# A change to a kernel

A Trainium2 kernel in raw Bass. Each change is traced through the code before it is run; then its result is given, and at the end why.

## The inputs

From the reference program:

~~~python
D_MODEL = 1024
BATCH = 1
SEQ = 256
DEPTH = 2
N_MIXERS = 2
N_A = (DEPTH + N_MIXERS - 1) // N_MIXERS
N_B = DEPTH // N_MIXERS
RWKV_HEAD = 64
RWKV_HEADS = D_MODEL // RWKV_HEAD
D_DECAY_LORA = max(32, int(round(1.8 * D_MODEL ** 0.5 / 32)) * 32)
D_AAA_LORA = max(32, int(round(1.8 * D_MODEL ** 0.5 / 32)) * 32)
D_MV_LORA = max(32, int(round(1.3 * D_MODEL ** 0.5 / 32)) * 32)
D_GATE_LORA = max(32, int(round(0.6 * D_MODEL ** 0.8 / 32)) * 32)
GN_EPS = RWKV_HEAD * 1e-5
ATT_HEADS = 16
ATT_HEAD_DIM = D_MODEL // ATT_HEADS
KV_LATENT = 128
IDX_HEADS = 8
IDX_DIM = 64
TOPK_MAX = 256
TOPK_DIV = 4
Q_BLOCK = 128
DSA_PROJ = ATT_HEADS * ATT_HEAD_DIM + KV_LATENT + IDX_HEADS * IDX_DIM + IDX_DIM + IDX_HEADS
REL_BUCKETS = 32
REL_MAX_DIST = 128
FFN_HIDDEN = -(-8 * D_MODEL // (3 * 256)) * 256
DEEPNORM_ALPHA = (2 * DEPTH) ** 0.25
DEEPNORM_BETA = (8 * DEPTH) ** -0.25
LN_EPS = 1e-5
DEPTH_2 = 4
N_MIXERS_2 = 3
N_FOX_LAYERS = (DEPTH_2 + 2) // 3
def setup_inputs(seed=0):
    out = dict(first_inputs(seed))
    for name, value in second_inputs(seed + 1).items():
        if name != "x":
            out[name + "_2"] = value
    return out
def setup_inputs(seed=0):
    import zlib
    import numpy as np
    out = dict(_drawn_inputs(seed))
    spreads = {}
    factors = {'rwkv_w1': 5.678,
     'rwkv_w2': 6.048,
     'rwkv_a1': 2.706,
     'rwkv_a2': 2.688,
     'rwkv_k_k': 5.525,
     'rwkv_k_a': 3.451,
     'rwkv_lnx_g': 4.338,
     'rwkv_lnx_b': 4.184,
     'dsa_kv_norm': 6.44,
     'fox_q_gain_2': 8.0,
     'fox_k_gain_2': 8.0,
     'gla_o_gain_2': 4.555,
     'gdn_o_gain_2': 5.702}
    for name, (base, spread) in spreads.items():
        noise = np.random.default_rng([zlib.crc32(name.encode()), seed]).standard_normal(out[name].shape)
        drawn = base * np.exp(spread * noise) if base else spread * noise
        out[name] = jnp.asarray(drawn.astype(out[name].dtype))
    for name, factor in factors.items():
        out[name] = (out[name] * factor).astype(out[name].dtype)
    return out
~~~

## The kernel

This version passes the check below. Parts that the changes do not touch are left out, as marked.

~~~python
from contextlib import ExitStack, contextmanager
import numpy as np
import concourse.bass as bass
from concourse import mybir
F32 = mybir.dt.float32
F32R = mybir.dt.float32r
U32 = mybir.dt.uint32
ALU = mybir.AluOpType
ACT = mybir.ActivationFunctionType
AX_X = mybir.AxisListType.X
P = 128
T = 256
NT = T // P
D = 1024
KD = D // P
COLS = 512
KG = 4
NRAW = 3
NSPL = 3
# ... lines 20 to 24 left out
def constants():
# ... lines 26 to 39 left out
    for i in range(NT):
        parts.append((f"causal{i}", np.where(key <= P * i + s, 0.0, NEG)))
    parts.append(("strict", np.where(t < s, 0.0, NEG)))
    parts.append(("incl_t", np.where(s <= t, 0.0, NEG)))
    parts.append(("gram_mask", np.concatenate([s < t, s <= t, s < t, s <= t], 1)))
    for n in range(7):
        low = ((s >> (n + 1)) == (t >> (n + 1))) & ((s >> n) & 1 == 1) & ((t >> n) & 1 == 0)
        parts.append((f"low{n}", low))
    for n in range(7):
        low = ((s >> (n + 1)) == (t >> (n + 1))) & ((s >> n) & 1 == 1) & ((t >> n) & 1 == 0)
        parts.append((f"up{n}", low.T))
    parts.append(("half0", s < mid))
    parts.append(("half1", s >= mid))
    parts.append(("mhalf", np.full((P, 32), -0.5)))
# ... lines 54 to 57 left out
    parts.append(("buckets", np.arange(P)[:, None] == bucket[None, :]))
    where, at = {}, 0
# ... lines 60 to 63 left out
class Core:
    def __init__(self, nc, a, ctx):
        self.nc, self.a, self.ctx = nc, a, ctx
        self.names = 0
        _, self.where = constants()
        ncon = sum(w for _, w in self.where.values())
# ... lines 70 to 75 stand in the diff
        self.gates = self.fixed("gates", [P, D])
        self.condz = self.fixed("condz", [P, KD, 32])
        self.modc = self.fixed("modc", [P, 2, 6 * KD])
        self.raw = self.fixed("w_raw", [P, NRAW, KG, COLS])
        self.s0 = self.at
        top = end // 32 * 32
        size = NSPL * KG * COLS * 4
        self.lo_at, self.hi_at = top - size, top - 2 * size
        self.htl_at = self.hi_at - 8192
# ... lines 85 to 89 left out
        self.hi_done = ctx.enter_context(nc.semaphore("w_hi_done"))
        self.lo_done = ctx.enter_context(nc.semaphore("w_lo_done"))
        self.used = ctx.enter_context(nc.semaphore("w_split_used"))
# ... lines 93 to 101 stand in the diff
        t = self.nc.alloc_sbuf_tensor_at(name, shape, dt, offset=self.at)
        self.at += -(-n // 32) * 32
        return t
    def place(self, name, shape, offset, dt=F32):
        n = int(np.prod(shape[1:])) * 4
        assert offset + n <= 229344, (name, offset, n)
# ... lines 108 to 115 stand in the diff
                self.place("act_lo", [P, n, T], hi + n * T * 4, F32R))
    def c(self, name, rows=P):
        at, w = self.where[name]
        return self.con[0:rows, at:at + w]
    def plan(self, name, w, blocks, direct=False):
        ktot = w.shape[0] // P
        job = []
        for cols in blocks:
# ... lines 124 to 126 left out
            for k0 in range(0, ktot, KG):
                nk = min(KG, ktot - k0)
                g = len(self.chunks)
                kind = sum(c["direct"] == direct for c in self.chunks)
                self.chunks.append(dict(g=g, slot=g % NRAW, direct=direct, idx=kind, k0=k0, nk=nk,
                                        width=width, w=w, cols=cols))
                blk.append(self.chunks[-1])
            job.append(blk)
        self.jobs.setdefault(name, []).extend(job)
    def landed(self, c):
        return 16 * sum(len(d["cols"]) for d in self.chunks[:c["g"] + 1] if d["slot"] == c["slot"])
    def issue(self, sp, upto):
        upto = min(upto, len(self.chunks))
        while self.issued < upto:
            c = self.chunks[self.issued]
            if c["g"] >= NRAW:
                old = self.chunks[c["g"] - NRAW]
                sp.wait_ge(self.direct if old["direct"] else self.lo_done, old["idx"] + 1)
                if not old["direct"]:
                    sp.wait_ge(self.hi_done, old["idx"] + 1)
            at = 0
            for c0, n in c["cols"]:
                src = c["w"][c["k0"] * P:(c["k0"] + c["nk"]) * P, c0:c0 + n].rearrange("(k p) n -> p k n", p=P)
# ... lines 150 to 156 stand in the diff
            act.wait_ge(self.used, c["idx"] - NSPL + 1)
# ... lines 158 to 163 stand in the diff
            dve.wait_ge(self.used, c["idx"] - NSPL + 1)
        self.nc.vector.tensor_tensor(lo[:, s, 0:c["nk"], 0:c["width"]], self.raw[:, c["slot"], 0:c["nk"], 0:c["width"]],
                                     hi[:, s, 0:c["nk"], 0:c["width"]].bitcast(F32), ALU.subtract).then_inc(self.lo_done, 1)
    def mm_block(self, pe, blk, hi, lo, xh, xl, out, ready=None):
        nc = self.nc
        for c in blk:
# ... lines 170 to 172 left out
            s, w = c["idx"] % NSPL, c["width"]
            for t in range(NT):
                for j in range(c["nk"]):
# ... lines 176 to 179 left out
                    nc.tensor.matmul(out(t)[:, 0:w], xh[:, k, tok], hi[:, s, j, 0:w], start=first, stop=False)
                    nc.tensor.matmul(out(t)[:, 0:w], xh[:, k, tok], lo[:, s, j, 0:w], start=False, stop=False)
                    r = nc.tensor.matmul(out(t)[:, 0:w], xl[:, k, tok], hi[:, s, j, 0:w], start=False, stop=last)
# ... lines 183 to 211 left out
SH1, SC1, GT1, SH2, SC2, GT2 = range(6)
def stage_init(core, early):
# ... lines 214 to 216 left out
    with core.stage("init") as (block, sem):
# ... lines 218 to 235 left out
        def _(pe):
            pe.wait_ge(sem("ident"), 16)
            pe.wait_ge(sem("rows"), 16 * 7)
            for i, n in enumerate((88, P, 96)):
# ... lines 240 to 242 left out
        def _(act):
            act.wait_ge(sem("turned"), 1)
            for i, n in enumerate((88, P, 96)):
# ... lines 246 to 255 left out
class Ada:
    def __init__(self, core, at, items, banks):
        self.core, self.items, self.banks = core, items, banks
        self.part = [core.place("ada_part", [P, COLS], at + 2048 * i) for i in range(2)]
    def pe_sums(self, pe, sem, n):
        core, ps = self.core, self.core.ps
# ... lines 262 to 264 left out
        for c in core.jobs[f"ada{l}"][b]:
            pe.wait_ge(core.wsem[c["slot"]], core.landed(c))
            for j in range(c["nk"]):
                k = c["k0"] + j
                r = core.nc.tensor.matmul(ps[32 * j:32 * j + 32, self.banks[0], :], core.condz[:, k, :],
                                          core.raw[:, c["slot"], j, :], start=(k < KG), stop=(k >= KG))
            r.then_inc(core.direct, 1)
    def pe_turn(self, pe, sem, n):
        core, ps = self.core, self.core.ps
# ... lines 274 to 280 left out
    def act_part(self, act, sem, n):
        core = self.core
        l, b = self.items[n]
        act.wait_ge(core.direct, core.jobs[f"ada{l}"][b][-1]["idx"] + 1)
# ... lines 285 to 287 left out
    def dve_cols(self, dve, sem, n):
        core = self.core
# ... lines 290 to 293 left out
        core.nc.vector.scalar_tensor_tensor(core.modc[:, l, nb * b:nb * b + nb], core.ps[:, self.banks[1], 0:nb], one,
                                            core.cols[:, ADA_B + 48 * l + nb * b:ADA_B + 48 * l + nb * b + nb],
                                            ALU.add, ALU.add).then_inc(sem("ada_cols"), 1)
# ... lines 297 to 338 left out
class Source:
    def __init__(self, core, kind, at, src=None, scale=None, ln=None, mod=None):
        self.core, self.kind, self.src, self.scale, self.ln, self.mod = core, kind, src, scale, ln, mod
        self.hi, self.lo = core.act_pair()
# ... lines 343 to 357 left out
    def pool(self, pool, sem):
        nc, core = self.core.nc, self.core
# ... lines 360 to 363 left out
        if self.kind == "ln":
# ... lines 365 to 368 left out
            for t in range(NT):
                pool.wait_ge(sem("xg"), t + 1)
                nc.gpsimd.tensor_tensor(core.x[:, t, :], core.x[:, t, :], self.gb[:, 1, :], ALU.add).then_inc(sem("xgb"), 1)
    def dve_norm(self, dve, sem):
        nc, core = self.core.nc, self.core
        if self.kind == "ln":
# ... lines 375 to 380 left out
            for t in range(NT):
                dve.wait_ge(sem("mv"), t + 1)
                nc.vector.tensor_scalar(self.ve[:, t:t + 1], self.mv[:, t, 1:2], LN_EPS, None, ALU.add).then_inc(sem("ve"), 1)
# ... lines 384 to 389 left out
            nc.vector.tensor_tensor(self.bs, self.sc, column(core, ml, sh), ALU.add).then_inc(sem("gs"), 1)
# ... lines 391 to 393 left out
        elif self.kind == "rms":
            for t in range(NT):
                dve.wait_ge(sem("ss"), t + 1)
                nc.vector.tensor_scalar(self.ve[:, t:t + 1], self.ss[:, t:t + 1], 1.0 / D, RMS_EPS, ALU.mult, ALU.add).then_inc(sem("ve"), 1)
    def act_squares(self, act, sem):
        nc, core = self.core.nc, self.core
# ... lines 400 to 404 left out
        nc, core = self.core.nc, self.core
# ... lines 406 to 411 left out
    def pe(self, pe, sem):
        nc, core, ps = self.core.nc, self.core, self.core.ps
        frm = {"plain": self.src, "rms": core.x, "ln": self.xn if self.kind == "ln" else None}[self.kind]
# ... lines 415 to 422 left out
    def act_hi(self, act, sem, b):
# ... lines 424 to 426 left out
        if self.kind == "plain":
            nc.scalar.copy(self.hi[:, 2 * b:2 * b + 2, :], frm).then_inc(sem("xhi"), 2)
            return
        for j in range(2):
            k = 2 * b + j
            if self.kind == "ln":
                r = nc.scalar.activation(self.hi[:, k, :], frm[:, j, :], ACT.Identity, scale=self.gs[:, k:k + 1], bias=self.bs[:, k:k + 1])
            else:
                r = nc.scalar.activation(self.hi[:, k, :], frm[:, j, :], ACT.Copy, scale=self.scale[:, k:k + 1])
            r.then_inc(sem("xhi"), 1)
    def dve_lo(self, dve, sem, b):
# ... lines 438 to 441 left out
        if self.kind == "plain":
            nc.vector.tensor_tensor(self.lo[:, two, :], frm, self.hi[:, two, :].bitcast(F32), ALU.subtract).then_inc(sem("xlo"), 2)
        elif self.kind == "rms":
            for j in range(2):
                k = 2 * b + j
                nc.vector.scalar_tensor_tensor(self.lo[:, k, :], frm[:, j, :], self.scale[:, k:k + 1], self.hi[:, k, :].bitcast(F32),
                                               ALU.mult, ALU.subtract).then_inc(sem("xlo"), 1)
        else:
            for j in range(2):
                k = 2 * b + j
                nc.vector.tensor_scalar(self.full[:, k, :], frm[:, j, :], self.gs[:, k:k + 1], self.bs[:, k:k + 1],
                                        ALU.mult, ALU.add).then_inc(sem("xfull"), 1)
            dve.wait_ge(sem("xfull"), 2 * b + 2)
            nc.vector.tensor_tensor(self.lo[:, two, :], self.full[:, two, :], self.hi[:, two, :].bitcast(F32), ALU.subtract).then_inc(sem("xlo"), 2)
# ... lines 456 to 466 left out
    def dve_lead(self, dve, sem, split):
# ... lines 468 to 471 left out
            self.dve_lo(dve, sem, b)
            if b == 1:
                split(1)
# ... lines 475 to 481 stand in the diff
    made = isinstance(src, Source)
    xh, xl = (src.hi, src.lo) if made else src
    chunks = [c for blk in job for c in blk]
    hi, lo = core.split_rings()
    ends = {blk[-1]["idx"]: n for n, blk in enumerate(job)}
    with core.stage(name) as (block, sem):
        def steady(eng, who, split, lead):
            due, done = [], 0
            if lead is not None:
                lead(lambda m: split(chunks[m]))
                done = 3
            def take(n):
                if on == who:
                    eng.wait_ge(core.used, job[n][-1]["idx"] + 1)
# ... lines 496 to 502 stand in the diff
                    split(c)
                if c["idx"] in ends:
                    due.append(ends[c["idx"]])
# ... lines 506 to 508 left out
        def _(sp):
            if made:
                src.sync(sp, sem)
            if ("sync", 0) in side:
                side["sync", 0](sp, sem)
            core.issue(sp, chunks[-1]["g"] + 1 + NRAW)
        @block.tensor
        def _(pe):
            if made:
                src.pe(pe, sem)
            for n, blk in enumerate(job):
                if n >= 2:
                    pe.wait_ge(sem("taken"), per_block * (n - 1))
                core.mm_block(pe, blk, hi, lo, xh, xl, lambda t: core.ps[:, 2 * (n % 2) + t, :],
                              src.ready(pe, sem) if made and n == 0 else None)
                if ("pe", n) in side:
                    side["pe", n](pe, sem)
        @block.scalar
        def _(act):
            steady(act, "act", lambda c: core.split_hi(act, hi, c),
                   (lambda split: src.act_lead(act, sem, split)) if made else None)
        @block.vector
        def _(dve):
            steady(dve, "dve", lambda c: core.split_lo(dve, hi, lo, c),
                   (lambda split: src.dve_lead(dve, sem, split)) if made else None)
        if made or ("pool", 0) in side:
            @block.gpsimd
            def _(pool):
                if made:
                    src.pool(pool, sem)
                if ("pool", 0) in side:
                    side["pool", 0](pool, sem)
def copy_out(core, dst, src):
    def evac(act, n, out, sem):
        if src.kind == "rms":
            act.wait_ge(sem("rstd"), 1)
        for t in range(NT):
            scale = src.rs[:, t:t + 1] if src.kind == "rms" else 1.0
            core.nc.scalar.activation(dst(n, t), out(t), ACT.Copy, scale=scale).then_inc(sem("taken"), 1)
    return evac
def residual_out(core, gated, at):
    nc = core.nc
    tmp = core.place("gy", [P, D // COLS, NT, COLS], at) if gated else None
    def evac(dve, n, out, sem):
        cols = slice(n * COLS, n * COLS + COLS)
        if gated:
            dve.wait_ge(sem("gates"), n + 1)
        for t in range(NT):
            if not gated:
                nc.vector.tensor_tensor(core.x[:, t, cols], core.x[:, t, cols], out(t), ALU.add).then_inc(sem("taken"), 1)
            else:
                nc.vector.tensor_tensor(tmp[:, n, t, :], out(t), core.gates[:, cols], ALU.mult).then_inc(sem("taken"), 1)
        if gated:
            dve.wait_ge(sem("taken"), n * NT + NT)
            nc.vector.scalar_tensor_tensor(core.x[:, :, cols], core.x[:, :, cols], ALPHA, tmp[:, n, :, :],
                                           ALU.mult, ALU.add).then_inc(sem("res"), 1)
    return evac
def gate_sides(core, l, part):
    nc, ps = core.nc, core.ps
    cols = column(core, l, part)
    def spread(pe, sem):
        for h in range(2):
            for j in range(4):
                k = 4 * h + j
                r = nc.tensor.matmul(ps[:, 4 + h, j * P:j * P + P], cols[:, k:k + 1].broadcast_to([P, P]), core.c("ident"), start=True, stop=True)
            r.then_inc(sem("spread"), 1)
    def copied(act, sem):
        for h in range(2):
            act.wait_ge(sem("spread"), h + 1)
            nc.scalar.copy(core.gates[:, h * COLS:h * COLS + COLS], ps[:, 4 + h, :]).then_inc(sem("gates"), 1)
    return {("pe", 0): spread, ("act", 0): copied}
def stage_ln(core, name, l, i):
# ... lines 581 to 587 left out
    with core.stage(name) as (block, sem):
# ... lines 589 to 597 left out
        def _(dve):
# ... lines 599 to 601 left out
            for t in range(NT):
# ... lines 603 to 605 left out
                nc.vector.tensor_scalar(ve[:, t:t + 1], mv[:, t, 1:2], LN_EPS, None, ALU.add).then_inc(sem("ve"), 1)
# ... lines 607 to 609 left out
                nc.vector.tensor_scalar(xc[:, t, :], core.x[:, t, :], mv[:, t, 0:1], rs[:, t:t + 1],
                                        ALU.subtract, ALU.mult).then_inc(sem("xc"), 1)
            dve.wait_ge(sem("xc"), 2)
# ... lines 613 to 619 stand in the diff
    hi, lo = core.split_rings()
    act_s = core.place("ffn_s", [P, 2, NT, T], at)
    h_s = core.place("ffn_h", [P, 2, NT, T], at + 4096)
    nb = len(job)
    with core.stage(f"ffn_in{l}") as (block, sem):
        @block.sync
        def _(sp):
            src.sync(sp, sem)
            core.issue(sp, chunks[-1]["g"] + 1 + NRAW)
# ... lines 629 to 641 left out
        def _(pe):
            src.pe(pe, sem)
            for n, blk in enumerate(job):
                if n >= 2:
                    pe.wait_ge(sem("h"), NT * (n - 1))
                core.mm_block(pe, blk, hi, lo, src.hi, src.lo, lambda t: ps[:, 2 * (n % 2) + t, :], src.ready(pe, sem) if n == 0 else None)
# ... lines 648 to 651 left out
        def _(act):
# ... lines 653 to 658 left out
            def high(n):
                act.wait_ge(sem("hturn"), n + 1)
                nc.scalar.copy(gh[:, 2 * n:2 * n + 2, :], ps[:, 4 + n % 2, :].rearrange("p (k t) -> p k t", t=T)).then_inc(sem("ghi"), 1)
            src.act_lead(act, sem, lambda m: core.split_hi(act, hi, chunks[m]))
            for m, c in enumerate(chunks):
                if m >= 3:
                    core.split_hi(act, hi, c)
                if m >= 3 and m % 2 == 1:
# ... lines 667 to 674 stand in the diff
            def up(n):
                for t in range(NT):
                    dve.wait_ge(sem("silu"), NT * n + t + 1)
# ... lines 678 to 681 left out
            def low(n):
                dve.wait_ge(sem("ghi"), n + 1)
                nc.vector.tensor_tensor(gl[:, 2 * n:2 * n + 2, :], ps[:, 4 + n % 2, :].rearrange("p (k t) -> p k t", t=T),
                                        gh[:, 2 * n:2 * n + 2, :].bitcast(F32), ALU.subtract).then_inc(sem("glo"), 1)
            src.dve_lead(dve, sem, lambda m: core.split_lo(dve, hi, lo, chunks[m]))
            for m, c in enumerate(chunks):
                if m >= 3:
                    core.split_lo(dve, hi, lo, c)
                if m >= 3 and m % 2 == 1:
# ... lines 691 to 706 stand in the diff
    with core.stage("store") as (block, sem):
        @block.sync
        def _(sp):
# ... lines 710 to 713 left out
class RwkvMemory:
    def __init__(self, core):
        o = core.s0
        self.r, self.k, self.v, self.lw, self.a, self.g = (
            core.place(n, [P, NT, D], o + 8192 * i) for i, n in enumerate(("r", "k", "v", "lw", "a", "g")))
        self.free = o + 6 * 8192
def mix(core, dve, sem, m, dx, h, xs):
    for k in range(KD):
        mu = core.cols[:, MU + m * KD + k:MU + m * KD + k + 1]
        core.nc.vector.scalar_tensor_tensor(xs[:, k, :], dx[:, k, :], mu, h[:, k, :], ALU.mult, ALU.add).then_inc(sem("xs"), 1)
def stage_rwkv_in(core, m, h, dx, xs, low_w):
# ... lines 725 to 727 left out
    chunks = [c for blk in job for c in blk]
    per = len(chunks) // 3
    used = lambda n: chunks[n]["idx"] + 1
    hi, lo = core.split_rings()
    xh, xl = core.act_pair()
    part = [slice(q * KG, q * KG + KG) for q in range(2)]
    with core.stage("rwkv_in") as (block, sem):
        def steps(split, taken, operand, mixed):
            for n in range(len(chunks) + NSPL):
                if n % per == 0 and n < len(chunks):
# ... lines 738 to 741 left out
                if n > per and n < len(chunks) and n % per in (1, 2):
                    operand(n // per, n % per - 1)
                if n >= NSPL + 1 and (n - NSPL) % 2 == 1:
                    taken((n - NSPL) // 2)
                if n < len(chunks):
                    split(chunks[n])
        @block.sync
        def _(sp):
# ... lines 750 to 753 left out
            core.issue(sp, chunks[-1]["g"] + 1 + NRAW)
            sp.wait_ge(sem("low_w"), 48)
        @block.tensor
        def _(pe):
            for n, blk in enumerate(job):
                if n >= 2:
                    pe.wait_ge(sem("taken"), NT * (n - 1))
                ready = (lambda k: pe.wait_ge(sem("xlo"), n // 2 * 2 + k // KG)) if n % 2 == 0 else None
                core.mm_block(pe, blk, hi, lo, xh, xl, lambda t: ps[:, 2 * (n % 2) + t, :], ready)
        @block.scalar
        def _(act):
            def operand(i, q):
                act.wait_ge(sem("xs"), KD * i + KG * q + KG)
# ... lines 767 to 769 left out
            def taken(n):
                act.wait_ge(core.used, used(2 * n + 1))
                for t in range(NT):
                    dst = (m.r, m.k, m.v)[n // 2][:, t, n % 2 * COLS:n % 2 * COLS + COLS]
                    nc.scalar.copy(dst, ps[:, 2 * (n % 2) + t, :]).then_inc(sem("taken"), 1)
            steps(lambda c: core.split_hi(act, hi, c), taken, operand, lambda i: None)
        @block.vector
        def _(dve):
# ... lines 778 to 790 left out
            steps(lambda c: core.split_lo(dve, hi, lo, c), lambda n: None, operand, mixed)
            mixed(3)
def stage_rwkv_lora(core, m, w, h, dx, xs, low_w, at):
# ... lines 794 to 807 left out
    with core.stage("rwkv_lora") as (block, sem):
        @block.sync
        def _(sp):
            def load(dst, src):
                sp.dma_start(dst, src).then_inc(sem("weights"), 16)
# ... lines 813 to 869 left out
        def _(act):
# ... lines 871 to 877 left out
            for u in range(12):
                i, t, c = u // 4, u // 2 % 2, u % 2
                act.wait_ge(sem("up"), u + 1)
                dst = (m.a, m.lw, m.g)[i][:, t, c * COLS:c * COLS + COLS]
                nc.scalar.activation(dst, ps[:, 4 + u % 4, :], ACT.Copy if i == 2 else ACT.Sigmoid).then_inc(sem("up_out"), 1)
# ... lines 883 to 941 left out
    def __init__(self, core, at, upper=False):
        self.core, self.ps, self.upper = core, core.ps, upper
# ... lines 944 to 990 left out
        nc, core = self.core.nc, self.core
# ... lines 992 to 1169 left out
def finish_step(core, m, w, dve, sem, t, i, made):
# ... lines 1171 to 1180 left out
    elif i == 2:
        r = v.tensor_tensor(by_head(Y), by_head(Y), bc_in(mean, 64), ALU.add)
# ... lines 1183 to 1186 left out
    elif i == 5:
        r = v.tensor_scalar(var, var, 1.0 / 64, GN_EPS, ALU.mult, ALU.add)
# ... lines 1189 to 1195 left out
    elif i == 8:
        r = v.tensor_tensor(Y, Y, rows[:, 1, :], ALU.add)
    elif i == 9:
        if not made:
            dve.wait_ge(sem("bonus"), 1)
        r = v.tensor_tensor(Y, Y, w["bv"][:, t, :], ALU.add)
# ... lines 1202 to 1217 left out
def rwkv(core, later):
# ... lines 1219 to 1242 left out
    at = m.free
# ... lines 1244 to 1247 left out
    at = part
# ... lines 1249 to 1262 left out
    w["fin"] = core.place("fin", [P, D], fin_at)
    for t in range(NT):
        half = len(later) // 2
# ... lines 1266 to 1272 stand in the diff
TOPK = 64
DSA_N = D + LAT + IH * 64 + 64 + IH
# ... lines 1275 to 1290 left out
        src = bass.AP(tensor=a["bias_rows"].tensor, offset=0, ap=[[1, P], [2 * T, AH], [1, T]])
# ... lines 1292 to 1310 left out
def stage_dsa_prepare(core, w):
# ... lines 1312 to 1315 left out
    with core.stage("dsa_prepare") as (block, sem):
# ... lines 1317 to 1359 left out
        def _(dve):
            dve.wait_ge(sem("ss"), 2)
            nc.vector.tensor_scalar(st[:, 2:4], st[:, 0:2], 1.0 / LAT, RMS_EPS, ALU.mult, ALU.add).then_inc(sem("ms"), 1)
# ... lines 1363 to 1370 left out
def stage_dsa_select(core, w):
    nc, ps = core.nc, core.ps
    score, relu, work, top, sel = w["score"], w["relu"], w["work"], w["top"], w["sel"]
    with core.stage("dsa_select") as (block, sem):
# ... lines 1375 to 1405 left out
        def _(dve):
            link = Link(dve, sem("dve"))
            for t in range(NT):
                nk = P * (t + 1)
                for h in range(IH):
# ... lines 1411 to 1415 left out
                    nc.vector.scalar_tensor_tensor(score[:, t, 0:nk], relu[:, n % 4, 0:nk], w["wi"][:, t, h:h + 1], other,
                                                   ALU.mult, ALU.add).then_inc(sem("sum"), 1)
# ... lines 1418 to 1426 left out
def stage_dsa_attend(core, w):
# ... lines 1428 to 1430 left out
    with core.stage("dsa_attend") as (block, sem):
# ... lines 1432 to 1470 left out
        def _(pool):
            for n, (t, g) in enumerate(units):
# ... lines 1473 to 1475 left out
                nc.gpsimd.tensor_tensor(bm[:, n % 2, :, 0:nk], w["bias"][:, 4 * g:4 * g + 4, T - nk:T],
                                        bc_out(w["sel"][:, t, 0:nk], 4), ALU.add).then_inc(sem("bm"), 1)
        @block.vector
        def _(dve):
            def top(n):
# ... lines 1481 to 1486 left out
                for j in range(4):
                    nc.vector.tensor_tensor_reduce(out=lg[:, n % 2, j, 0:nk],
                                                   in0=ps[:, 2 * (n % 2) + j // 2, (j % 2) * T:(j % 2) * T + nk],
                                                   in1=bm[:, n % 2, j, 0:nk], scale=1.0, scalar=-3.0e38,
                                                   op0=ALU.add, op1=ALU.max, accum_out=mx[:, 4 * n + j:4 * n + j + 1]).then_inc(sem("max"), 1)
# ... lines 1492 to 1503 left out
            for n, (t, g) in enumerate(units):
# ... lines 1505 to 1531 left out
def dsa(core):
    at = core.s0
# ... lines 1534 to 1546 left out
    src = Source(core, "ln", at, ln=(0, 1), mod=(1, SH1, SC1))
    stage_project(core, "dsa_in", src,
                  copy_out(core, lambda b, t: w["proj"][:, t, b * COLS:min(b * COLS + COLS, DSA_N)], src), "act", side=bias_sides(core, w))
    at = keep
# ... lines 1551 to 1559 left out
    at = part
    for name, shape in (("lg", [P, 2, 4, T]), ("bm", [P, 2, 4, T]), ("mx", [P, 64]), ("sm", [P, 64]), ("pt", [P, NT, 4, P]),
                        ("ol", [P, 4, P])):
# ... lines 1563 to 1569 stand in the diff
    nc, a, ps = core.nc, core.a, core.ps
    st, sq, gains, fb, lf, tmp = w["st"], w["sq"], w["gains"], w["fb"], w["lf"], w["tmp"]
    by_head = lambda x: x[:, :, :].rearrange("p i (h j) -> p (i h) j", j=P)
# ... lines 1573 to 1575 left out
    side = {}
    def on(eng, n):
        def add(fn):
            side[eng, n] = fn
        return add
    @on("sync", 0)
# ... lines 1582 to 1585 left out
    @on("dve", 1)
    def _(dve, sem):
        dve.wait_ge(sem("fb"), 16)
        dve.wait_ge(sem("taken"), NT)
        nc.vector.tensor_tensor(lf[:, :, :], w["f"][:, :, :], bc_out(fb[:, :], NT), ALU.add).then_inc(sem("f"), 1)
# ... lines 1591 to 1596 left out
    @on("act", 1)
# ... lines 1598 to 1602 left out
    @on("dve", 2)
# ... lines 1604 to 1607 left out
    @on("pe", 1)
# ... lines 1609 to 1622 left out
    def sums(s):
        def fn(dve, sem):
# ... lines 1625 to 1627 left out
            nc.vector.tensor_scalar(st[:, 32 + 16 * s:48 + 16 * s], st[:, 16 * s:16 * s + 16], 1.0 / P, RMS_EPS, ALU.mult, ALU.add).then_inc(sem("ms"), 1)
        return fn
    @on("pool", 0)
# ... lines 1631 to 1661 left out
    for s in range(2):
        side["act", 2 + 2 * s] = squares(s)
        side["dve", 3 + 2 * s] = sums(s)
        side["dve", 4 + 2 * s] = norm(s)
        side["pe", 5 + 2 * s] = turn(s)
        side["act", 5 + 2 * s] = turned(s)
    return side
def stage_fox_attend(core, w, i):
# ... lines 1670 to 1673 left out
    with core.stage(f"fox{i}_attend") as (block, sem):
# ... lines 1675 to 1701 left out
        def _(pe):
            pe.wait_ge(sem("ntri"), 2)
            logits(pe, 0)
            for n, (t, g) in enumerate(units):
# ... lines 1706 to 1718 left out
        def _(dve):
            nc.vector.tensor_copy(w["ntri"][:, 0:P], core.c("neg_tri")).then_inc(sem("ntri"), 1)
            nc.vector.memset(w["ntri"][:, P:T], -1.0).then_inc(sem("ntri"), 1)
            def top(n):
# ... lines 1723 to 1727 left out
                for j in range(4):
                    nc.vector.tensor_tensor_reduce(out=lg[:, n % 2, j, 0:nk],
                                                   in0=ps[:, 2 * (n % 2) + j // 2, (j % 2) * T:(j % 2) * T + nk],
                                                   in1=core.c(f"causal{t}")[:, 0:nk], scale=1.0, scalar=-3.0e38,
                                                   op0=ALU.add, op1=ALU.max, accum_out=mx[:, 4 * n + j:4 * n + j + 1]).then_inc(sem("max"), 1)
# ... lines 1733 to 1748 left out
            for n, (t, g) in enumerate(units):
# ... lines 1750 to 1759 left out
        def _(act):
            nc.scalar.activation(w["z"][:, :, :], w["z"][:, :, :], ACT.Silu).then_inc(sem("z"), 1)
            for n, (t, g) in enumerate(units):
# ... lines 1763 to 1768 left out
def fox(core, layer, i):
    at = core.s0
# ... lines 1771 to 1779 left out
    def dst(b, t):
# ... lines 1781 to 1783 left out
    def dst(b, t):
# ... lines 1785 to 1788 left out
                        ("grow", [2, P]), ("ntri", [P, T]), ("qt", [P, KD, T]), ("kt", [P, KD, T])):
        put(name, shape)
# ... lines 1791 to 1801 stand in the diff
def gla_sides(core, w, i):
    nc, a, ps = core.nc, core.a, core.ps
    q, k, gl, la, tmp = w["q"], w["k"], w["gl"], w["la"], w["tmp"]
    ep, en, qt, kt, glt, up = w["ep"], w["en"], w["qt"], w["kt"], w["glt"], w["up"]
    side = {}
    def on(eng, n):
        def add(fn):
            side[eng, n] = fn
        return add
    @on("sync", 0)
# ... lines 1812 to 1814 left out
    @on("dve", 0)
    def _(dve, sem):
        nc.vector.memset(gl[:, :, 16:17], 1.0).then_inc(sem("one"), 1)
    @on("pe", 1)
    def _(pe, sem):
        pe.wait_ge(sem("one"), 1)
        pe.wait_ge(sem("taken"), NT)
        for t in range(NT):
            r = nc.tensor.transpose(ps[0:17, 4, t * P:t * P + P], gl[:, t, :], core.c("ident"))
        r.then_inc(sem("glt_mm"), 1)
    @on("act", 1)
# ... lines 1826 to 1828 left out
    @on("pe", 2)
# ... lines 1830 to 1834 left out
    @on("dve", 2)
# ... lines 1836 to 1842 left out
    @on("act", 3)
# ... lines 1844 to 1850 left out
    @on("dve", 3)
# ... lines 1852 to 1855 left out
    @on("pe", 4)
# ... lines 1857 to 1864 left out
    @on("act", 4)
# ... lines 1866 to 1872 left out
    @on("dve", 4)
# ... lines 1874 to 1879 left out
    @on("pe", 5)
# ... lines 1881 to 1889 left out
    @on("act", 5)
# ... lines 1891 to 1894 left out
    return side
def stage_gla_tiles(core, w, i):
# ... lines 1897 to 1899 left out
    with core.stage(f"gla{i}_tiles") as (block, sem):
# ... lines 1901 to 1916 left out
                pe.wait_ge(sem("at"), t + 1)
# ... lines 1918 to 1939 left out
        def _(dve):
# ... lines 1941 to 1946 left out
                                          ps[:, t, :].rearrange("p (h t) -> p h t", t=P)).then_inc(sem("at"), 1)
# ... lines 1948 to 1954 left out
            nc.vector.tensor_scalar(st[:, 8:16], st[:, 0:8], 1.0 / LV, RMS_EPS, ALU.mult, ALU.add).then_inc(sem("ms"), 1)
# ... lines 1956 to 1961 left out
def gla(core, layer, i):
    at = core.s0
# ... lines 1964 to 1972 left out
    put("gl", [P, NT, 17])
    put("o", [P, NT, D])
    def dst(b, t):
# ... lines 1976 to 1979 left out
        return w["gl"][:, t, 0:16]
    def dst(b, t):
        if b == 0:
            return w["gl"][:, t, 0:16]
# ... lines 1984 to 1986 left out
    for name, shape in (("glt", [17, T]), ("up", [17, COLS]), ("la", [P, NT, COLS]), ("tmp", [P, NT, COLS]), ("ep", [P, NT, COLS]),
                        ("en", [P, NT, COLS]), ("across", [P, LH]), ("qt", [P, LH, T]), ("kt", [P, LH, T])):
        put(name, shape)
# ... lines 1990 to 2001 stand in the diff
GDN_N = CONV_N + VH * P + 2 * VH
CK = CONV_N // P
def gdn_sides(core, w, i):
    nc, ps = core.nc, core.ps
    u, ut, acc = w["u"], w["ut"], w["acc"]
    side = {}
# ... lines 2008 to 2023 left out
    def conv(dve, sem, c):
# ... lines 2025 to 2029 left out
        for j in range(4):
            for k in range(4):
# ... lines 2032 to 2036 left out
                else:
                    dve.wait_ge(sem("taps"), 12 * c + 4 * (j - 1) + k + 1)
                    r = nc.vector.scalar_tensor_tensor(acc[:, c % 2, k, :], ut[:, c % 2, k, j:j + T], tap, acc[:, c % 2, k, :], ALU.mult, ALU.add)
# ... lines 2040 to 2066 left out
    for c in range(5):
        side["pe", c + 2] = step("pe", c, turn, (back,))
        side["act", c + 2] = step("act", c, turned, (silu, backed))
        if c < 4:
            side["dve", c + 2] = lambda dve, sem, c=c: conv(dve, sem, c)
    return side
def stage_gdn_prepare(core, w, i):
# ... lines 2074 to 2076 left out
    with core.stage(f"gdn{i}_prepare") as (block, sem):
# ... lines 2078 to 2103 left out
        def _(dve):
            link = Link(dve, sem("dve"))
            dve.wait_ge(sem("vec"), 32)
            link(nc.vector.tensor_tensor(sc[:, 0, :, :], ab[:, :, 0:VH], bc_out(vec[:, 1, :], NT), ALU.add))
# ... lines 2108 to 2112 left out
            nc.vector.tensor_scalar(st[:, 16:32], st[:, 0:16], RMS_EPS, None, ALU.add).then_inc(sem("ss"), 1)
# ... lines 2114 to 2133 left out
                r = nc.tensor.matmul(ps[:, 7, 16 + 8 * t:24 + 8 * t], core.c("after"), g[:, t, :], start=True, stop=True)
# ... lines 2135 to 2169 left out
def stage_gdn_tile(core, w, i, t):
# ... lines 2171 to 2174 left out
    with core.stage(f"gdn{i}_tile{t}") as (block, sem):
# ... lines 2176 to 2263 left out
        def _(dve):
            for c in range(4):
                dve.wait_ge(sem("diff"), c + 1)
                dst, mask = (dec, "strict") if c < 2 else (dect, "incl_t")
                nc.vector.tensor_tensor(dst[:, 4 * (c % 2):4 * (c % 2) + 4, :], heads(ps[:, 2 + c, :]), bc_out(core.c(mask), 4),
                                        ALU.add).then_inc(sem("masked"), 1)
# ... lines 2270 to 2280 left out
            def pause(n):
# ... lines 2282 to 2284 left out
                if t and n in (0, 2):
                    dve.wait_ge(sem("from_state"), n // 2 + 1)
                    dst, scale = ((rhs, w["begc"]), (qs, w["egc"]))[n // 2]
                    for c in range(2):
                        hs = slice(4 * c, 4 * c + 4)
                        nc.vector.tensor_tensor(dst[:, hs, :], heads(ps[:, c, :]), bc_in(scale[:, t, hs], P), ALU.mult).then_inc(sem("ks"), 1)
# ... lines 2291 to 2299 left out
            for c in range(2):
# ... lines 2301 to 2304 left out
                else:
                    nc.vector.tensor_tensor(out, heads(ps[:, 6 + c, :]), qs[:, hs, :], ALU.add).then_inc(sem("o"), 1)
# ... lines 2307 to 2319 left out
def gdn(core, layer, i):
    at = core.s0
# ... lines 2322 to 2330 left out
    def dst(b, t):
# ... lines 2332 to 2336 left out
    def dst(b, t):
# ... lines 2338 to 2350 left out
    src = Source(core, "rms", at, scale=core.cols[:, NORM_W + layer * KD:NORM_W + layer * KD + KD])
    stage_project(core, f"gdn_in{i}", src, copy_out(core, dst, src), "act", side=gdn_sides(core, w, i))
    at = part
# ... lines 2354 to 2360 left out
        put(name, shape)
    w["inv"] = Inverse(core, at, upper=True)
    assert at + 12288 <= core.s2
# ... lines 2364 to 2370 stand in the diff
    b = blocks(n)
    return b[-1:] + b[:-1]
def plan_mod(core, items):
    for l, b in items:
        core.plan(f"ada{l}", core.a["ada_w"][l], [(b * COLS, COLS)], direct=True)
def plan_weights(core, first, later):
# ... lines 2377 to 2379 left out
    on = core.on
    for l in range(2):
        if on(f"mix{l}") and l == 0:
            for i, n in enumerate("rkv"):
                core.plan(f"rwkv_{n}", a["rwkv_w_rkv"][0, i], blocks(D))
            plan_mod(core, later)
            core.plan("rwkv_out", a["rwkv_w_out"][0], blocks(D))
        elif on(f"mix{l}"):
            core.plan("dsa_in", a["dsa_w_in"][0], blocks(DSA_N))
            core.plan("dsa_out", a["dsa_w_out"][0], blocks(D))
        if on(f"ffn{l}"):
            core.plan(f"ffn_in{l}", a["ffn_w_in"][l], ffn_cols)
            core.plan(f"ffn_out{l}", a["ffn_w_out"][l], blocks(D))
    for layer in range(4):
        if on(f"sec{layer}"):
# ... lines 2395 to 2398 left out
def program(nc, a, only=None):
    with ExitStack() as ctx:
        core = Core(nc, a, ctx)
        core.on = lambda what: only is None or what in only.split("+")
        mod = [(l, n) for l in range(2) for n in range(6 * D // COLS)]
        wanted = [(l, n) for l, n in mod if core.on(f"mix{l}") or core.on(f"ffn{l}")]
        if core.on("mix0"):
            first, later = mod[0:2 * D // COLS], mod[2 * D // COLS:]
        else:
            first, later = wanted, []
        plan_weights(core, first, later)
# ... lines 2410 to 2412 left out
        if core.on("mix0"):
            rwkv(core, later)
        if core.on("ffn0"):
            ffn(core, 0)
        if core.on("mix1"):
            dsa(core)
        if core.on("ffn1"):
            ffn(core, 1)
            stage_ln(core, "ln11", 1, 1)
        for layer in range(4):
            if core.on(f"sec{layer}"):
# ... lines 2424 to 2448 left out
~~~

## The check

Each version is built for the chip and then run in the instruction-level simulator with its race detector on. The run must end, and the outputs must be finite and agree with the reference within bounds. A version can fail by a data race, a semaphore race, a deadlock, NaN or inf, wrong values, a read of memory that it has not written, or a refusal by the build. The simulator fills memory that was never written with NaN and refuses most reads of bytes that still belong to an earlier tile.

## Change 1, to the kernel above

~~~diff
--- before.py
+++ after.py
@@ -70,6 +70,7 @@
         base = 16640
         end = 229344
         self.at = base
+        self.names = 0
         self.x = self.fixed("x_res", [P, NT, D])
         self.con = self.fixed("con", [P, ncon])
         self.cols = self.fixed("cols", [P, 384])
@@ -93,9 +94,12 @@
         self.direct = ctx.enter_context(nc.semaphore("w_raw_used"))
         self.loaded = ctx.enter_context(nc.semaphore("x_and_consts_loaded"))
         self.stored = ctx.enter_context(nc.semaphore("out_stored"))
+        self.rings = (self.place("w_hi", [P, NSPL, KG, COLS], self.hi_at, F32R),
+                      self.place("w_lo", [P, NSPL, KG, COLS], self.lo_at, F32R))
         self.numbers, self.cleared = list(nc.free_semaphores), []
         self.chunks, self.jobs = [], {}
         self.issued = 0
+        self.hi_made, self.lo_made = set(), set()
         self.at_end = False
     def fixed(self, name, shape, dt=F32):
         n = int(np.prod(shape[1:])) * 4
@@ -108,8 +112,7 @@
         self.names += 1
         return self.nc.alloc_sbuf_tensor_at(f"{name}_{self.names}", shape, dt, offset=offset)
     def split_rings(self):
-        return (self.place("w_hi", [P, NSPL, KG, COLS], self.hi_at, F32R),
-                self.place("w_lo", [P, NSPL, KG, COLS], self.lo_at, F32R))
+        return self.rings
     def act_pair(self, at_hi=None, n=KD):
         hi = self.hth_at if at_hi is None else at_hi
         return (self.place("act_hi", [P, n, T], hi, F32R),
@@ -150,7 +153,17 @@
                 sp.dma_start(self.raw[:, c["slot"], 0:c["nk"], at:at + n], src).then_inc(self.wsem[c["slot"]], 16)
                 at += n
             self.issued += 1
+    def ahead(self, c, n):
+        out = []
+        for d in self.chunks[c["g"] + 1:c["g"] + 1 + n]:
+            if d["direct"]:
+                break
+            out.append(d)
+        return out
     def split_hi(self, act, hi, c):
+        if c["g"] in self.hi_made:
+            return
+        self.hi_made.add(c["g"])
         s = c["idx"] % NSPL
         act.wait_ge(self.wsem[c["slot"]], self.landed(c))
         if c["idx"] >= NSPL:
@@ -158,6 +171,9 @@
         self.nc.scalar.copy(hi[:, s, 0:c["nk"], 0:c["width"]],
                             self.raw[:, c["slot"], 0:c["nk"], 0:c["width"]]).then_inc(self.hi_done, 1)
     def split_lo(self, dve, hi, lo, c):
+        if c["g"] in self.lo_made:
+            return
+        self.lo_made.add(c["g"])
         s = c["idx"] % NSPL
         dve.wait_ge(self.hi_done, c["idx"] + 1)
         if c["idx"] >= NSPL:
@@ -475,7 +491,7 @@
         split(2)
         if self.kind == "rms":
             self.dve_norm(dve, sem)
-def stage_project(core, name, src, evac, on, per_block=NT, side=None):
+def stage_project(core, name, src, evac, on, per_block=NT, side=None, ahead=0):
     nc = core.nc
     job = core.jobs[name]
     side = side or {}
@@ -496,7 +512,7 @@
                     evac(eng, n, lambda t: core.ps[:, 2 * (n % 2) + t, 0:job[n][0]["width"]], sem)
                 if (who, n) in side:
                     side[who, n](eng, sem)
-            for m, c in enumerate(chunks):
+            for m, c in enumerate(chunks + core.ahead(chunks[-1], ahead)):
                 while due and c["idx"] - NSPL >= job[due[0]][-1]["idx"]:
                     take(due.pop(0))
                 if m >= done:
@@ -613,7 +629,7 @@
             nc.vector.tensor_tensor(xc[:, :, :], xc[:, :, :], bc_out(gb[:, 0, :], NT), ALU.mult).then_inc(sem("xg"), 1)
             dve.wait_ge(sem("xg"), 1)
             nc.vector.tensor_tensor(core.x[:, :, :], xc[:, :, :], bc_out(gb[:, 1, :], NT), ALU.add).then_inc(sem("x"), 1)
-def stage_ffn_in(core, l, src, gh, gl, at):
+def stage_ffn_in(core, l, src, gh, gl, at, ahead):
     nc, ps = core.nc, core.ps
     job = core.jobs[f"ffn_in{l}"]
     chunks = [c for blk in job for c in blk]
@@ -667,8 +683,13 @@
                     gate((m - 3) // 2)
                     if m >= 5:
                         high((m - 5) // 2)
+            later = core.ahead(chunks[-1], ahead)
+            for c in later[:2]:
+                core.split_hi(act, hi, c)
             gate(nb - 1)
             high(nb - 2)
+            for c in later[2:]:
+                core.split_hi(act, hi, c)
             high(nb - 1)
         @block.vector
         def _(dve):
@@ -691,16 +712,22 @@
                     up((m - 3) // 2)
                     if m >= 5:
                         low((m - 5) // 2)
+            later = core.ahead(chunks[-1], ahead)
+            for c in later[:2]:
+                core.split_lo(dve, hi, lo, c)
             up(nb - 1)
             low(nb - 2)
+            for c in later[2:]:
+                core.split_lo(dve, hi, lo, c)
             low(nb - 1)
 def ffn(core, l):
     gh = core.place("ffn_gh", [P, F // P, T], core.s0, F32R)
     gl = core.place("ffn_gl", [P, F // P, T], core.s0 + 22528, F32R)
     at = core.s0 + 2 * 22528
     src = Source(core, "ln", at, ln=(l, 0), mod=(l, SH2, SC2))
-    stage_ffn_in(core, l, src, gh, gl, at + 24576 + 256)
-    stage_project(core, f"ffn_out{l}", (gh, gl), residual_out(core, True, at), "dve", side=gate_sides(core, l, GT2))
+    stage_ffn_in(core, l, src, gh, gl, at + 24576 + 256, 3)
+    stage_project(core, f"ffn_out{l}", (gh, gl), residual_out(core, True, at), "dve", side=gate_sides(core, l, GT2),
+                  ahead=2 + l)
 def stage_store(core):
     nc, a = core.nc, core.a
     core.at_end = True
@@ -1266,7 +1293,7 @@
         stage_rwkv_tile(core, m, w, t, later[t * half:t * half + half])
     stage_rwkv_finish(core, m, w, 1)
     stage_project(core, "rwkv_out", Source(core, "plain", None, src=m.r), residual_out(core, True, m.free), "dve",
-                  side=gate_sides(core, 0, GT1))
+                  side=gate_sides(core, 0, GT1), ahead=2)
 AH = 16
 LAT = 128
 IH = 8
@@ -1563,7 +1590,7 @@
         put(name, shape)
     stage_dsa_attend(core, w)
     stage_project(core, "dsa_out", Source(core, "plain", None, src=w["o"]), residual_out(core, True, core.s0), "dve",
-                  side=gate_sides(core, 1, GT1))
+                  side=gate_sides(core, 1, GT1), ahead=2)
 FH = 8
 FOX_N = 4 * D + FH
 def fox_sides(core, w, i):
@@ -1791,11 +1818,11 @@
     src = Source(core, "rms", at, scale=core.cols[:, NORM_W + layer * KD:NORM_W + layer * KD + KD])
     w["sq"] = src.xn
     assert at + SOURCE_BYTES <= core.s1
-    stage_project(core, f"fox_in{i}", src, copy_out(core, dst, src), "act", side=fox_sides(core, w, i))
+    stage_project(core, f"fox_in{i}", src, copy_out(core, dst, src), "act", side=fox_sides(core, w, i), ahead=3)
     for name, shape in (("lg", [P, 2, 4, T]), ("mx", [P, 32]), ("sm", [P, 32]), ("pt", [P, 2, NT, 4, P])):
         put(name, shape)
     stage_fox_attend(core, w, i)
-    stage_project(core, f"fox_out{i}", Source(core, "plain", None, src=w["o"]), residual_out(core, False, None), "dve")
+    stage_project(core, f"fox_out{i}", Source(core, "plain", None, src=w["o"]), residual_out(core, False, None), "dve", ahead=2)
 LH = 4
 LV = 256
 GLA_N = 3 * D + 16
@@ -1990,12 +2017,12 @@
     part = at
     assert at + SOURCE_BYTES <= core.s1
     src = Source(core, "rms", at, scale=core.cols[:, NORM_W + layer * KD:NORM_W + layer * KD + KD])
-    stage_project(core, f"gla_in{i}", src, copy_out(core, dst, src), "act", side=gla_sides(core, w, i))
+    stage_project(core, f"gla_in{i}", src, copy_out(core, dst, src), "act", side=gla_sides(core, w, i), ahead=3)
     at = part
     for name, shape in (("at", [P, NT, LH, P]), ("state", [P, LH, LV]), ("sq", [P, NT, D]), ("rows", [P, LV]), ("st", [P, 16])):
         put(name, shape)
     stage_gla_tiles(core, w, i)
-    stage_project(core, f"gla_out{i}", Source(core, "plain", None, src=w["o"]), residual_out(core, False, None), "dve")
+    stage_project(core, f"gla_out{i}", Source(core, "plain", None, src=w["o"]), residual_out(core, False, None), "dve", ahead=2)
 QH = 4
 VH = 8
 CONV_N = 2 * QH * P + VH * P
@@ -2364,7 +2391,7 @@
     for t in range(NT):
         stage_gdn_tile(core, w, i, t)
     stage_gdn_finish(core, w, i, 1)
-    stage_project(core, f"gdn_out{i}", Source(core, "plain", None, src=w["o"]), residual_out(core, False, None), "dve")
+    stage_project(core, f"gdn_out{i}", Source(core, "plain", None, src=w["o"]), residual_out(core, False, None), "dve", ahead=2)
 def blocks(n, at=0):
     return [(at + c, min(COLS, n - c)) for c in range(0, n, COLS)]
 def in_blocks(n):
~~~

### Trace

1. Hunks in order.
- `Core.__init__`: `self.names = 0` is set again; `self.rings` is placed once at `hi_at`/`lo_at`; sets `hi_made`, `lo_made` are added.
- `split_rings` returns the stored pair.
- `ahead(c, n)`: the next n chunks after `c`, stopping at a direct one.
- `split_hi`/`split_lo`: return early for a chunk already split. They touch raw slots, ring slots, `wsem`, `used`, `hi_done`, `lo_done`.
- `stage_project`: the `steady` loop runs over `chunks + core.ahead(...)`.
- `stage_ffn_in`: two later chunks are split before the last gate/up, the third before the last high/low.
- Callers: ffn_in 3, ffn_out 2 + l, rwkv_out 2, dsa_out 2, fox_in 3, fox_out 2, gla_in 3, gla_out 2, gdn_out 2. No ahead for rwkv_in, dsa_in, gdn_in.

2. Ring creation. `place` needs `self.names`, which is 0 at that point, and `hi_at`, `lo_at`, assigned before. Size is 3*4*512*4 = 24576 each; `top` = 229344 // 32 * 32 = 229344, so `lo_at` = 204768 and `hi_at` = 180192. The assert is met with equality for lo. These are the bytes each stage placed before; only the handle is shared, with F32R kept. Closed by `alloc_sbuf_tensor_at(..., offset=offset)`.

3. Will the raw data of an ahead chunk be there in the earlier stage? Take a last chunk g = L. The stage's sync engine runs `core.issue(sp, chunks[-1]["g"] + 1 + NRAW)`, which issues L+1, L+2 and L+3. L+3 uses the slot of L and waits for `lo_done` and `hi_done` of L. Both are produced by ordinary splits preceding the ahead ones on each queue. The largest ahead is 3, never L+4. Closed for data and for this cycle.

4. Can the `wsem` wait be met by the wrong increments? `landed(c)` counts every DMA in that slot up to c. The next DMA in the slot is issued only after `hi_done` and `lo_done` for c, so the wait at that total needs all of c's increments of 16. That meets the Trainium skill's DMA warning that only the full count shows the data landed.

5. Ring slot reuse. For non-direct idx L+1 the engine waits `used >= L-1`, so chunk L-2 is finished; L+2 needs L-1; L+3 needs L. The waits use `idx`, and `ahead` stops at a direct chunk, so the non-direct indices stay consecutive. `hi_done` still counts in idx order since Act makes the chunks in the same sequence, each once. The skip drops the wait and increment together, and the count has already been given. A later `dve.wait_ge(self.hi_done, c["idx"] + 1)` still names the right chunk.

6. `steady`, `rwkv_out`: two blocks of two chunks, idx a..a+3. Ahead idx a+4: a+1 >= end of block 0 (a+1), so `take(0)` runs, then the split waits for chunk a+1. Ahead a+5: a+2 >= a+3 is false; the split waits for a+2, which PE reaches without a `taken` wait because n = 1. Does PE's side `spread` after block 0 hold it? It needs only `cols` and the identity. Ahead idx are not in `ends`, so no extra block is taken. The left-over take of block 1 is in lines 506 to 508, left out but existing before. No cycle.

7. `fox_in`, 4104 columns: nine blocks, 18 chunks, ahead 3. L+1 takes block 7 (end L-2), L+2 takes nothing, L+3 takes block 8. Can Act and DVE block each other? Both reach the same take set before the same split. Sides go up to ("act", 7), ("pe", 7) and ("dve", 6). L+2 needs chunk L-1 of block 8, which follows PE side 7; that turn depends on DVE norm 6, taken at an earlier chunk. PE's block 8 waits `taken` for blocks 0 to 6, already evacuated. Then Act takes block 8 before splitting L+3, and PE needs nothing from that split to finish. `gla_in`, 3088 columns, has seven blocks with sides up to 5, so the margin is the same.

8. `stage_ffn_in`: 11 blocks of 512, 22 chunks. At m = 21 Act does gate(9), high(8); DVE does up(9), low(8). Then `later[:2]`: L+1 needs block 9 done; L+2 needs the first chunk of block 10, whose PE wait is `h >= 18`, blocks 0 to 8, made by up(8) at m = 19. Both splits of L precede gate(9)/up(9). The suspicion is a PE turn sitting before block 10: lines 648 to 651 are left out, but turn(9) could need at most h(9), from up(9), and the bank emptied by high(7)/low(7), both earlier in the queues. L+3 waits for chunk L, the rest of block 10. It sits before high(10)/low(10), and PE needs neither for chunk L. No cycle.

9. Do the split bytes survive until the next stage? ffn_in to ffn_out, ffn_out0 to dsa_in, dsa_out and rwkv_out to ffn_in, fox_out to gla_in, gla_out to gdn_in and gdn_out to fox_in show no ring-overwriting stage between, and each following stage already uses the rings itself, so its own buffers stay off them.
The real risk is a stage in between. fox_in to fox_attend: `lg` 8192, `mx` 128, `sm` 128, `pt` 8192, together 16640 bytes, starting where `at + SOURCE_BYTES <= core.s1`. gla_tiles from `part`: 4096 + 4096 + 8192 + 1024 + 64 = 17472. The definitions of s1 and SOURCE_BYTES are left out. The rms Source here holds an 8 KiB `xn` and an 8 KiB `full`, and the activation pair's 16 KiB lies below `hi_at` as `htl_at` = hi_at - 8192 indicates. With s1 at the pair's base, neither stage reaches 180192.

10. ffn_out1 to `ln11` to fox_in: the three ring slots must survive `stage_ln`. It needs `xc` (8 KiB), `gb` (8 KiB) and small statistics; their offsets are left out. Nothing printed puts them at the rings, far above s0.
The stages with large scratch (`rwkv_in`, `dsa_in`, `gdn_in`, whose `Inverse` is bounded by a different limit, `core.s2`) are precisely those with no ahead.

11. Next-stage lead. `lead` calls `split(chunks[m])` for m = 0..2 and `done = 3`; made ones are skipped, and with ahead 2 chunk 2 waits `used` for the previous stage's last chunk, already done. The made sets are filled at build time per engine, so both engines skip consistently. PE's `mm_block` sees lo counts already reached. At the program's end the slice in `ahead` is short or empty.

12. Operands: the added instructions are the same ScalarE copy and VectorE subtract, SBUF to SBUF, so no new legality or PSUM question arises.

13. Weighing: no definite fault was met. The riskiest new access is PE's read of ring slots carried through fox_attend, gla_tiles and ln11; the bound `assert at + SOURCE_BYTES <= core.s1` and the omission of ahead for the large stages support it. The residual doubt is the unprinted placement in `stage_ln` and the value of s1. The forecast is a pass.

Verdict before the run: it passes the check (chance of passing: 85 in 100).

### Result

The version passed the check.

## Why change 1 passed

A near version read memory that it had not written, or went out of bounds:

~~~text
RuntimeError: Attempt to read data for sbuf tensor w_hi_70_3570 (id: 82) accessed memory that's potentially conflicting with
  - w_hi_60_3322 (line 110, 
~~~

From that version to this one:

~~~diff
--- before.py
+++ after.py
@@ -71,4 +71,5 @@
         end = 229344
         self.at = base
+        self.names = 0
         self.x = self.fixed("x_res", [P, NT, D])
         self.con = self.fixed("con", [P, ncon])
@@ -94,4 +95,6 @@
         self.loaded = ctx.enter_context(nc.semaphore("x_and_consts_loaded"))
         self.stored = ctx.enter_context(nc.semaphore("out_stored"))
+        self.rings = (self.place("w_hi", [P, NSPL, KG, COLS], self.hi_at, F32R),
+                      self.place("w_lo", [P, NSPL, KG, COLS], self.lo_at, F32R))
         self.numbers, self.cleared = list(nc.free_semaphores), []
         self.chunks, self.jobs = [], {}
@@ -110,6 +113,5 @@
         return self.nc.alloc_sbuf_tensor_at(f"{name}_{self.names}", shape, dt, offset=offset)
     def split_rings(self):
-        return (self.place("w_hi", [P, NSPL, KG, COLS], self.hi_at, F32R),
-                self.place("w_lo", [P, NSPL, KG, COLS], self.lo_at, F32R))
+        return self.rings
     def act_pair(self, at_hi=None, n=KD):
         hi = self.hth_at if at_hi is None else at_hi
~~~

The change splits some weight chunks in an earlier stage than the one that uses them: `split_hi` and `split_lo` write ring slots in one stage, and the matmuls of a later stage read them (`fox_attend` stands between `fox_in` and `fox_out`), since the early return on `hi_made`/`lo_made` skips the second split. The place that could most easily break is the name under which those bytes are read. In the near version `split_rings` still called `self.place("w_hi", ...)` for each stage, so each stage got a new tensor at the same `hi_at`. The bytes carried over were written through one handle and read through another.

The message shows this: a read of `w_hi_70_3570` meets memory that conflicts with `w_hi_60_3322`. Both names come from `place`, which adds the `names` count; the addresses are equal, the tensors are not. The rule comes from the check's text and the message: the simulator refuses most reads of bytes that still belong to an earlier tile.

Here `self.rings` is placed once in `__init__` and `return self.rings` gives every stage that pair, so writer and reader share one tensor. `place` now runs inside the constructor and needs `self.names`; the constructor already set it to 0 at its top, so the added `self.names = 0` only repeats that. Order is kept by the `hi_done`, `lo_done` and `used` counts, which go by `idx` across stages.

On a chip. No chip run of this version is shown, and a pass in the simulator leaves that open.

The trace in hindsight. The forecast was right. Step 2 met the deciding line but closed it on bytes: "only the handle is shared"; that shared handle is what the near version lacked, and the trace never said that a second handle at the same address would be refused. Steps 3, 4, 5 and 11 close the waits and the skipped splits. Step 6 holds in "the split waits for a+2": idx a+5 with `NSPL` 3 waits `used >= a+3`, which is chunk a+2. Step 9 and step 10 rest on left-out lines, `s1`, `SOURCE_BYTES` and the offsets in `stage_ln`; the pass settles those doubts for the simulator. Step 8 rests on left-out lines 648 to 651.

To carry over. When a change lets one stage write a buffer that a later stage reads, check that both use one tensor handle, because this simulator refuses most reads, through a second tensor placed at the same address, of bytes that still belong to the first.
